# A change to a kernel

A Trainium2 kernel in raw Bass. Each change is traced through the code before it is run; then its result is given, and at the end why.

## The inputs

From the reference program:

~~~python
D_MODEL = 1024
BATCH = 1
SEQ = 256
DEPTH = 2
GRID_W = 64
N_Q_HEADS = 8
N_KV_HEADS = 2
HEAD_DIM = 64
Q_BLOCK = 128
ROPE_THETA = 10000.0
ATTN_WIDTH = N_Q_HEADS * HEAD_DIM
KV_WIDTH = N_KV_HEADS * HEAD_DIM
SGU_GROUPS = 8
SGU_WIDTH = 512
SGU_GROUP_DIM = SGU_WIDTH // SGU_GROUPS
SGU_CHUNK = 128
Q_END = ATTN_WIDTH
K_END = Q_END + KV_WIDTH
V_END = K_END + KV_WIDTH
Z_END = V_END + 2 * SGU_WIDTH
GA_END = Z_END + D_MODEL
IN_COLS = GA_END + D_MODEL
N_EXPERTS = 64
TOP_K = 8
N_GROUPS = 8
TOPK_GROUPS = 4
EXPERT_FF = 256
SHARED_FF = 256
ROUTED_SCALE = 2.5
MOE_BLOCK = 128
ALPHA = (2 * DEPTH) ** 0.25
BETA = (8 * DEPTH) ** -0.25
CTX_LEN = 256
N_MIXERS = 2
N_ATT = (DEPTH + 1) // 2
N_RWKV = DEPTH // 2
ATT_Q_HEADS = D_MODEL // HEAD_DIM
ATT_KV_HEADS = ATT_Q_HEADS // 4
ATT_GROUP = ATT_Q_HEADS // ATT_KV_HEADS
WINDOW = 128
BLOCK = 128
ROPE_BASE = 10000.0
RWKV_HEADS = D_MODEL // HEAD_DIM
DECAY_LORA = 64
ICLR_LORA = 64
GATE_LORA = 128
D_FF = 4 * D_MODEL
def setup_inputs(seed=0):
    out = dict(first_inputs(seed))
    for name, value in second_inputs(seed + 1).items():
        if name != "x":
            out[name + "_2"] = value
    return out
def setup_inputs(seed=0):
    import zlib
    import numpy as np
    out = dict(_drawn_inputs(seed))
    spreads = {}
    factors = {'q_scale': 8.0,
     'k_scale': 8.0,
     'sgu_ln_g': 8.0,
     'sgu_ln_b': 8.0,
     'b_spatial': 8.0,
     'w_branch_a': 2.785,
     'att_q_gain_2': 8.0,
     'att_k_gain_2': 8.0,
     'att_sink_2': 8.0,
     'rwkv_w1_2': 5.009,
     'rwkv_w2_2': 4.826,
     'rwkv_gn_g_2': 2.769,
     'rwkv_gn_b_2': 28.036}
    for name, (base, spread) in spreads.items():
        noise = np.random.default_rng([zlib.crc32(name.encode()), seed]).standard_normal(out[name].shape)
        drawn = base * np.exp(spread * noise) if base else spread * noise
        out[name] = jnp.asarray(drawn.astype(out[name].dtype))
    for name, factor in factors.items():
        out[name] = (out[name] * factor).astype(out[name].dtype)
    return out
~~~

## The kernel

This version passes the check below. Parts that the changes do not touch are left out, as marked.

~~~python
import math
from itertools import chain, groupby
from contextlib import ExitStack
import numpy as np
import concourse.bass as bass
from concourse import mybir
from concourse.alu_op_type import AluOpType as ALU
ACT = mybir.ActivationFunctionType
F32 = mybir.dt.float32
F32R = mybir.dt.float32r
AX = mybir.AxisListType.X
ALPHA = 4.0 ** 0.25
NRING = 5
# ... lines 14 to 21 left out
NQ = NR // 2
# ... lines 23 to 34 left out
ARENA = 35144
# ... lines 36 to 45 left out
        self.sem, self.at, self.n = sem, at, 0
    def __call__(self, key=None, by=1):
# ... lines 48 to 57 left out
        self.tiles, self.of = tiles, {}
        self.restart()
    def restart(self):
        self.freed, self.turn, self.among = [() for _ in self.tiles], 0, range(8)
    def take(self, key, *freed):
        i = self.among[self.turn % len(self.among)]
        self.turn += 1
        return self.hold(i, key, *freed)
    def hold(self, i, key, *freed):
        old, self.freed[i], self.of[key] = self.freed[i], freed, self.tiles[i]
        return self.tiles[i], old
class Slots:
    def __init__(self, tiles, places, landed):
        self.places, self.tiles, self.landed, self.of, self.at = places, tiles, landed, {}, {}
        self.restart()
    def restart(self):
        self.used, self.turn, self.size = [() for _ in self.tiles], 0, NRING
    def take(self, key, used):
        i = self.turn % self.size
        self.turn = i + 1
        old, self.used[i], self.of[key], self.at[key] = self.used[i], used, self.tiles[i], self.places[i]
        return i, self.tiles[i], old
# ... lines 80 to 88 left out
class ScalarSteps:
    def __init__(self, e, done):
        self.e, self.done = e, done
    def act(self, out, in_, func, key=None, bias=0.0, scale=1.0, accum=None):
        more = {} if accum is None else {"accum_out": accum}
        self.e.wait_ge(*self.done.now())
        self.e.activation(out, in_, func, bias=bias, scale=scale, **more).then_inc(*self.done(key))
    def cp(self, out, in_, key=None):
        self.act(out, in_, ACT.Copy, key)
    def fma(self, out, in_, scale, bias, key=None):
        self.act(out, in_, ACT.Identity, key, bias=bias, scale=scale)
class VectorSteps:
    def __init__(self, e, done):
        self.e, self.done = e, done
    def tt(self, out, a, b, op, key=None):
        self.e.wait_ge(*self.done.now())
        self.e.tensor_tensor(out, a, b, op).then_inc(*self.done(key))
    def stt(self, out, a, s, b, op0, op1, key=None):
        self.e.wait_ge(*self.done.now())
        self.e.scalar_tensor_tensor(out, a, s, b, op0, op1).then_inc(*self.done(key))
    def ts(self, out, a, s1, s2, op0, op1, key=None):
        more = (s1, None, op0) if op1 is None else (s1, s2, op0, op1)
        self.e.wait_ge(*self.done.now())
        self.e.tensor_scalar(out, a, *more).then_inc(*self.done(key))
    def fma(self, out, in_, scale, bias, key=None):
        self.ts(out, in_, scale, bias, ALU.mult, ALU.add, key)
    def red(self, out, a, op, key=None):
        self.e.wait_ge(*self.done.now())
        self.e.tensor_reduce(out, a, AX, op).then_inc(*self.done(key))
    def rcp(self, out, a, key=None):
        self.e.wait_ge(*self.done.now())
        self.e.reciprocal(out, a).then_inc(*self.done(key))
    def cp(self, out, a, key=None):
        self.e.wait_ge(*self.done.now())
        self.e.tensor_copy(out, a).then_inc(*self.done(key))
    def ms(self, out, value, key=None):
        self.e.wait_ge(*self.done.now())
        self.e.memset(out, value).then_inc(*self.done(key))
    def top8(self, out, a, key=None):
        self.e.wait_ge(*self.done.now())
        self.e.max(out, a).then_inc(*self.done(key))
    def drop8(self, out, vals, a, imm, key=None):
        self.e.wait_ge(*self.done.now())
        self.e.match_replace(out, vals, a, imm).then_inc(*self.done(key))
    def bns(self, out, a, key=None):
        self.e.wait_ge(*self.done.now())
        self.e.bn_stats(out, a).then_inc(*self.done(key))
    def bna(self, out, a, key=None):
        self.e.wait_ge(*self.done.now())
        self.e.bn_aggr(out, a).then_inc(*self.done(key))
    def scan(self, out, a, b, key=None):
        self.e.wait_ge(*self.done.now())
        self.e.tensor_tensor_scan(out, a, b, 0.0, ALU.mult, ALU.add).then_inc(*self.done(key))
def bc(a, dim, n):
    dims = [list(d) for d in a.ap]
    dims.insert(dim, [0, n])
    return bass.AP(a.tensor, a.offset, dims)
# ... lines 146 to 148 left out
    ins = None
    for i, (a, b) in enumerate(pairs):
        ins = pe.matmul(out, a, b, start=start and i == 0, stop=stop and i == len(pairs) - 1)
    return ins
def program(nc, D, out):
    ctx = ExitStack()
    with ctx:
        def sb(name, n):
            return ctx.enter_context(nc.sbuf_tensor(name, [128, n], F32))
        at = Values()
# ... lines 159 to 165 left out
        XS = sb("XS", 2048)
# ... lines 167 to 170 left out
        epsg = sb("epsg", 1)
# ... lines 172 to 182 left out
        psum = Banks([ctx.enter_context(nc.psum_tensor(f"ps{i}", [128, 512], F32)) for i in range(8)])
# ... lines 184 to 187 left out
        made = signal("pe_made")
        acted = signal("act_did")
        formed = signal("dve_did")
        filled = signal("pool_did")
# ... lines 192 to 198 stand in the diff
        VO = D["voff"]
        rw, rb, ltri, tri = (routing[:, i:j] for i, j in ((0, 512), (512, 576), (576, 640), (640, 832)))
        gate = [gates[:, 0:1024], gates[:, 1024:2048]]
        cr = condr[:, :].rearrange("p (k c) -> p k c", k=8)
        mv2 = mod2[:, :].rearrange("p (l v k s) -> p l v k s", l=2, v=6, k=8)
        XC = gates
        X = [XS[:, :].rearrange("p (k t) -> p k t", k=8), XC[:, :].rearrange("p (k t) -> p k t", k=8)]
        scanm = rw
        head_tables = routing[:, 512:832]
        head_one = [head_tables[:, 32 * h:32 * h + 32] for h in range(2)]
        head_two = [head_tables[:, 64 + 128 * h:192 + 128 * h] for h in range(2)]
        def vec(name, n=8):
            o = VO[name]
            return vecs[:, o:o + n]
        def keep_warm(pe, b, n):
            for _ in range(n):
                pe.matmul(b[:, 0:256], ident[:, :], condr[:, 0:256], start=True, stop=True)
        def carve(o, *sizes, end=ARENA):
            parts = []
            for n in sizes:
                parts.append(arena[:, o:o + n])
                o += n
            assert o <= end, o
            return parts
        def load(sp, key, used, src, parts=None, also=()):
# ... lines 224 to 231 left out
        def freed(pe, old):
            for key in old:
                reach(pe, *at[key])
        def reach(pe, sem, n):
            if reached.get(sem, 0) < n:
                pe.wait_ge(sem, n)
                reached[sem] = n
# ... lines 239 to 698 left out
        M = MixerMemory()
# ... lines 700 to 981 left out
        ACC = 4
# ... lines 983 to 1002 left out
        def rounds(l):
            for p in range(-1, NR):
                Q = (p + 3) // 2 if p % 2 else (p + 2) // 2
# ... lines 1006 to 1540 left out
        def add_gated(do, l, which, mt, b, nseg, key):
            for s in range(nseg):
                x = X[s][:, mt, :]
                do.stt(x, b[:, s * 256:s * 256 + 256], mv2[:, l, 3 * which + 2, mt, s:s + 1], x, ALU.mult, ALU.add,
                       key if s == nseg - 1 else None)
        def v8(a):
            return a.rearrange("p (k t) -> p k t", k=8)
        PRODUCTS = (1, 2, 6, 7, 5, 3, 4)
        FREES = {1: "t1", 2: "c11", 3: "c12", 4: "c21", 5: "c22", 6: "u2", 7: "u3"}
# ... lines 1550 to 1593 left out
        MLP = [MlpMemory(2), MlpMemory(1)]
# ... lines 1595 to 1762 left out
        def mlp_pool(pool, l, before):
            do = VectorSteps(pool, filled)
            pool.wait_ge(*at[*before])
            for i in range(16):
                sums_pool(pool, do, l, i)
# ... lines 1768 to 1870 left out
        OUT_AT = [(i, x) for i in range(10, 14) for x in range(2)]
# ... lines 1872 to 1894 left out
        B = AttentionMemory()
# ... lines 1896 to 1926 left out
        def turning_pe(pe, s, src, warm=0):
# ... lines 1928 to 2032 left out
        def attention_dve(dve, pump):
# ... lines 2034 to 2079 left out
            def context_added(i, x):
                if (i, x) in OUT_AT:
                    mt = OUT_AT.index((i, x))
                    x = X[1][:, mt, :]
                    dve.wait_ge(*at["attended", mt, 1])
                    do.stt(x, psum.of["attended", mt, 1][:, 0:256], mv2[:, 0, 2, mt, 1:2], x, ALU.mult, ALU.add,
                           ("attention added", mt, "context"))
            attend_dve(dve, pump, b_heads(), context_added)
            for mt in range(8):
# ... lines 2089 to 2094 stand in the diff
                    0, *[2048] * 7, 512, 512, 1088, 128, 8)
                self.base = 7 * 2048 + 1024 + 1088 + 128 + 8
                self.r, self.k, self.kk, self.b = (v8(a) for a in (r, k_, kk, b_))
# ... lines 2098 to 2110 left out
                self.Y = self.sg
                self.kd = v8(kd)
# ... lines 2113 to 2123 stand in the diff
                return self.vraw[:, i * 512 + c * 128:i * 512 + c * 128 + 128]
        R = ScanMemory()
# ... lines 2126 to 2143 left out
        def rwkv_pool(pool):
            ended(pool, ("mlp", 0), "pe", "act", "dve")
            pool.dma_start(R.cs, D["scan_c"]).then_inc(*tables["scan"](None, 16))
            pool.dma_start(R.bo, D["blockones"]).then_inc(*tables["scan"](None, 16))
            pool.dma_start(head_tables, D["heads"]).then_inc(*tables["scan"]("scan", 16))
            pool.wait_ge(*at["scan"])
            for s in (1, 0):
# ... lines 2151 to 2156 stand in the diff
                    next(second)
# ... lines 2158 to 2195 left out
        def features_pe(pe, s):
# ... lines 2197 to 2231 left out
            for k in range(8):
                ins = head_sum(pe, b, k, R.xx)
# ... lines 2234 to 2240 stand in the diff
                    b, old = psum.take(("gate low", d), ("gate low out", d))
# ... lines 2242 to 2244 left out
                    group(pe, b[:, 0:256], [(w[:, k, :], R.xg[:, k, :]) for k in range(8)]).then_inc(*made(("gate low", d)))
                for d in range(2):
# ... lines 2247 to 2249 left out
                    for q in range(4):
                        b, old = psum.take(("gate up", d, q), ("gate up out", d, q))
                        freed(pe, old)
                        for c in range(2):
                            mt = 2 * q + c
                            ins = pe.matmul(b[:, c * 256:c * 256 + 256], w[:, mt * 128:mt * 128 + 128], R.SG[d], start=True,
                                            stop=True)
                        ins.then_inc(*made(("gate up", d, q)))
# ... lines 2258 to 2264 stand in the diff
                freed(pe, old)
            keep_warm(pe, psum.of[key, "spread", 0], warm)
            reach(pe, *at[ready])
            for h in range(2):
                for j in range(4):
                    ins = pe.matmul(psum.of[key, "spread", j][:, h * 256:h * 256 + 256], head_two[h][32 * j:32 * j + 32, :],
                                    rows[32 * j:32 * j + 32, :], start=True, stop=True)
                    if h:
                        ins.then_inc(*made((key, "spread", j)))
        def spread_dve(dve, do, key, dst, done=None):
            for j in range(4):
                dve.wait_ge(*at[key, "spread", j])
                do.tt(dst[:, j:8:4, :], dst[:, j:8:4, :], psum.of[key, "spread", j][:, :].rearrange("p (c t) -> p c t", c=2),
                      ALU.mult, (key, "spread out", j))
        def sums_pe(pe, key, src, ready):
            reach(pe, *at["scan"])
            reach(pe, *at[ready])
            for q in range(4):
                b, old = psum.take((key, q), (key, "out", q))
                freed(pe, old)
                for c in range(2):
                    ins = pe.matmul(b[:, c * 256:c * 256 + 256], R.bo, src[:, 2 * q + c, :], start=True, stop=True)
                ins.then_inc(*made((key, q)))
        def features_act(act, s, before):
            do, key = ScalarSteps(act, acted), ("scan", s)
# ... lines 2290 to 2328 left out
        def decays_dve(dve, s, d):
            do, sg = VectorSteps(dve, formed), R.sg[d].rearrange("p k t -> p (k t)")
# ... lines 2331 to 2337 stand in the diff
            m = {0: 0, 1: 3, 2: 1, 3: 2, 4: 4, 5: 5}[m]
            for k in ks:
# ... lines 2340 to 2372 left out
            do, key = VectorSteps(dve, formed), ("scan", s)
# ... lines 2374 to 2398 left out
        def chunks(d):
            return range(4) if d == 0 else range(3, -1, -1)
        def in_turn(s, first, second, beside=()):
            beside, late = iter(beside), 2 * s
            for i in range(8):
                next(beside, None)
                if i >= late:
                    next(first)
            for _ in beside:
                pass
            for _ in range(late):
                next(first)
            ways = [first, second]
            while ways:
                for w in list(ways):
                    if next(w, "over") == "over":
                        ways.remove(w)
        def steps(s, d):
            order = list(chunks(d))
            for j, c in enumerate(order):
                if j:
                    z = "z", s, d, order[j - 1]
                else:
                    z = ("z", "start", d) if s == 1 else ("z", 1, d, order[-1])
                yield j, c, z, order[j + 1] if j < 3 else None
# ... lines 2424 to 2433 left out
        def scan_pe(pe, s, d):
            m, ne = SB[d], 2 if s == 0 else 1
            Z = R.Z[d]
            def bank(key, *freed_by):
                b, old = psum.take(key, *freed_by)
                freed(pe, old)
                return v8(b[:, :])
# ... lines 2441 to 2452 left out
            def turned_square(b, i, src):
                return pe.transpose(b[:, i::4, :], src, ident[:, :])
# ... lines 2455 to 2470 left out
            def read(y, G, away):
                for a, o in each_head():
                    k, i = seat(a, o)
                    r = other(k) if away else k
                    yield pe.matmul(y[a // 4][o, a % 4, :], m.VU[a // 4][r, i, :], G[r, i, 1, :],
                                    start=not away and a % 4 == 0, stop=away and a % 4 == 3)
# ... lines 2477 to 2486 left out
            def to_state(dz):
                for a, o in each_head():
                    _, i = seat(a, o)
                    yield pe.matmul(dz[o, a, :], m.BKN[a // 4][:, i, :], m.VU[a // 4][:, i, :], start=True, stop=True)
            def alternate(*ways):
# ... lines 2492 to 2498 stand in the diff
                reach(pe, *at[key("b")])
                reach(pe, *at[key("k")])
                banks = []
                for h in range(2):
# ... lines 2503 to 2511 left out
                        halves_ = [b[:, x:x + 256].rearrange("p (a e t) -> p a e t", a=4, e=1) for x in (0, 256)]
# ... lines 2513 to 2523 stand in the diff
                reach(pe, *at[key("first")])
                xn, = alternate(turned(xn, m.GL[0]))
# ... lines 2526 to 2582 left out
                last, = alternate(heads(b, m.GL[1], m.U1, cross=True))
                last.then_inc(*made(key("w")))
                yield
                if s == 0:
                    y = two_banks("y")
                    last, = alternate(read(y, m.GK, False))
                    last.then_inc(*made(key("y values")))
                b = bank(key("u"), key("u out", 0), key("u out", 1))
                reach(pe, *at[key("w out")])
                last, = alternate(heads(b, m.Xt, m.T, cross=True))
                last.then_inc(*made(key("u")))
                if s == 0:
                    reach(pe, *at[key("y values")])
# ... lines 2596 to 2607 stand in the diff
                    last.then_inc(*made(key("y")))
                yield
        def scan_act(act, s, d):
            do, m = ScalarSteps(act, acted), SB[d]
            def bank(key):
                return v8(psum.of[key][:, :])
            def out(dst, key):
                act.wait_ge(*at[key])
# ... lines 2616 to 2621 stand in the diff
                    act.wait_ge(*at["k", s, d, chunks(d)[j - 1]])
# ... lines 2623 to 2625 left out
                if d == 0:
                    if j:
                        act.wait_ge(*at["ar", s, d, chunks(d)[j - 1]])
# ... lines 2629 to 2633 left out
            for j, c, _, after in steps(s, d):
                def key(*what):
                    return what[0], s, d, c, *what[1:]
                if j == 0:
                    decays(0, c)
# ... lines 2639 to 2646 stand in the diff
                    if (s, d, j) == (0, 0, 2):
                        act.wait_ge(*at["rk", lev])
                        for k in (2 * lev - 2, 2 * lev - 1):
                            do.act(R.bonus[:, k, :], R.bonus[:, k, :], ACT.Copy, ("bonus part", lev) if k % 2 else None,
                                   scale=vec("r_k")[:, k:k + 1])
                    if lev == 4:
                        act.wait_ge(*at[key("vn")])
                        if after is not None:
# ... lines 2655 to 2660 stand in the diff
                    if lev < 4:
                        out(m.Xn, key("xn", lev))
# ... lines 2663 to 2668 stand in the diff
                out(m.U1, key("u1"))
                yield
# ... lines 2671 to 2686 stand in the diff
            def bank(key):
                return v8(psum.of[key][:, :])
            def from_the_end(c):
                sums = R.sg[d][:, :, c * 64:c * 64 + 64]
                do.tt(m.Ep[:, :, 1:65], bc(sums[:, :, 63], 2, 64), sums, ALU.subtract)
                do.cp(m.Ep[:, :, 0], sums[:, :, 63], ("from the end", s, d, c))
            def scaled(j, c):
                t = slice(c * 64, c * 64 + 64)
                if j:
                    dve.wait_ge(*at["y state" if s == 0 else "t", s, d, chunks(d)[j - 1]])
                dve.wait_ge(*at["decays", s, d, c])
# ... lines 2698 to 2703 left out
            for j, c, z, after in steps(s, d):
                def key(*what):
                    return what[0], s, d, c, *what[1:]
# ... lines 2707 to 2733 left out
                for lev in range(1, 5):
# ... lines 2735 to 2739 left out
                    if (s, d, j) == (0, 0, 3):
                        q = lev - 1
                        dve.wait_ge(*at["wide out", 0, 2, 3])
                        dve.wait_ge(*at["bonus", q])
# ... lines 2744 to 2749 left out
                dve.wait_ge(*at[key("w")])
# ... lines 2751 to 2765 stand in the diff
            def grown(j, c):
                t = slice(c * 64, c * 64 + 64)
                if j:
                    pool.wait_ge(*at["bkn", s, d, chunks(d)[j - 1], 1])
                pool.wait_ge(*at["inverse", s, d, c])
# ... lines 2771 to 2774 left out
            for j, c, z, after in steps(s, d):
                def key(*what):
                    return what[0], s, d, c, *what[1:]
# ... lines 2778 to 2786 left out
                for lev in range(1, 5):
# ... lines 2788 to 2792 left out
                    if (s, d, j) == (0, 0, 1):
# ... lines 2794 to 2804 stand in the diff
                next(ahead, None)
                yield
# ... lines 2807 to 2810 left out
        def ahead_pe(pe):
# ... lines 2812 to 2848 left out
        def ahead_dve(dve):
# ... lines 2850 to 2872 left out
            for q in range(4):
                f = slice(2 * q, 2 * q + 2)
                do.stt(xx[:, f, :], xx[:, f, :], 0.5, h[:, f, :], ALU.mult, ALU.subtract, ("shifted", 0) if q == 3 else None)
                yield
# ... lines 2877 to 2976 stand in the diff
            sp.dma_start(cond[:, :], D["cond"]).then_inc(*tables["cond"]("cond", 16))
# ... lines 2978 to 3029 left out
        def pool(gp):
            gp.memset(ident[:, :], 0.0).then_inc(*filled("zeros"))
            gp.wait_ge(*at["zeros"])
            gp.affine_select(out=ident[:, :], in_=ident[:, :], compare_op=ALU.not_equal, fill=1.0, base=0,
                             pattern=[[-1, 128]], channel_multiplier=1).then_inc(*filled("ident"))
            gp.dma_start(ltri, D["ltri"].partition_broadcast(128)).then_inc(*tables["ltri"]("ltri", 16))
            gp.dma_start(tri, D["tri"]).then_inc(*tables["tri"]("tri", 16))
            gp.wait_ge(*at["mod piece", 4 * FROM[0] - 1])
# ... lines 3038 to 3043 left out
            gate_bias(gp, 1, 5)
            moe_pool(gp, 1)
# ... lines 3046 to 3052 stand in the diff
        for engine in (sync, tensor, scalar, vector, pool):
            engine(rehearsal)
        at.counting = False
# ... lines 3056 to 3076 left out
    return np.stack([f(a[l]) for l in range(a.shape[0])])
def layout(I):
    I = {k: np.asarray(v) for k, v in I.items()}
    A = {}
# ... lines 3081 to 3137 left out
    order = np.zeros((128, 353), np.float32)
    later = sorted(range(len(FIRST), 64), key=lambda e: (-CAPS[e], e))
    order[:, list(range(len(FIRST))) + later] = np.arange(64)
    bias = 63.0 - np.arange(64)
    bias[list(FIRST)] = 2.0 ** 20 * (len(FIRST) - np.arange(len(FIRST)))
# ... lines 3143 to 3148 left out
    row, col = (t // 64 - 2).astype(np.float32), (t % 64 - 32).astype(np.float32)
# ... lines 3150 to 3157 left out
def layout2(I):
    A = {}
# ... lines 3160 to 3181 left out
    ar, ac = (t // 64).astype(np.float32)[:, None] * inv, (t % 64).astype(np.float32)[:, None] * inv
# ... lines 3183 to 3187 left out
    A["mask"] = np.ascontiguousarray(m.reshape(2, 128, 256).transpose(1, 0, 2)).reshape(128, 512)
    p = np.arange(128)
# ... lines 3190 to 3195 stand in the diff
    def half(m_):
        same = i[:, None] // (2 * m_) == i[None, :] // (2 * m_)
# ... lines 3198 to 3202 left out
    parts.append(np.tile(np.eye(64, dtype=np.float32), (2, 1)))
# ... lines 3204 to 3210 left out
    D, given = {}, {}
    for name, a in arrays.items():
        D[name] = nc.dram_tensor("in_" + name, a.shape, F32, kind="ExternalInput").ap()
# ... lines 3214 to 3219 left out
~~~

## The check

Each version is built for the chip and then run in the instruction-level simulator with its race detector on. The run must end, and the outputs must be finite and agree with the reference within bounds. A version can fail by a data race, a semaphore race, a deadlock, NaN or inf, wrong values, a read of memory that it has not written, or a refusal by the build. The simulator fills memory that was never written with NaN and refuses most reads of bytes that still belong to an earlier tile.

## Change 1, to the kernel above

~~~diff
--- before.py
+++ after.py
@@ -192,7 +192,7 @@
         out_landed = signal("out_landed")
         tables = {name: signal("s_" + name) for name in
                   ("vecs", "cond", "ltri", "tri", "x", "router", "gate_bias_2", "gate_bias_5", "mixer", "moe", "attention",
-                   "scan", "order")}
+                   "scan", "order", "gained")}
         place = [ARENA + (NRING - 1 - i) * 2048 for i in range(NRING + NEXTRA)]
         tiles = [arena[:, o:o + 2048] for o in place]
         weights = Slots(tiles, place, [signal(f"landed{i}") for i in range(NRING + NEXTRA)])
@@ -2089,6 +2089,8 @@
                 dve.wait_ge(*at["attended", mt, 0])
                 add_gated(do, 0, 0, mt, psum.of["attended", mt, 0], 1, ("attention added", mt))
             end("attention", "dve", formed)
+        READS = (0, 0, 256), (1, 64, 256), (1, 0, 64)
+        READ_AT = 3, 1, 0
         class ScanMemory:
             def __init__(self):
                 r, k_, kk, b_, sg0, sg1, vT, z0, z1, self.cs, self.bo, self.kvec = carve(
@@ -2113,11 +2115,17 @@
                 self.SG = s0, s1
                 self.rec, self.mix0 = v8(tiles[3]), v8(tiles[4])
                 self.G = [self.r, v8(tiles[4])]
-                self.tq, self.var = zip(*[carve(self.base + d * 9240, 2048, 512) for d in range(2)])
-                self.tq, self.var = [v8(a) for a in self.tq], [a[:, 0:256] for a in self.var]
+                tq0, var0, tq1, var1 = carve(self.base, 2048, 256, 1536, 192)
+                tq2, var2 = carve(self.base + 8600, 512, 64)
+                self.tq, self.var = [v8(a) for a in (tq0, tq1, tq2)], [var0, var1, var2]
+                self.shared = self.b
+                self.gained = [scanm[:, 128 * h:128 * h + 128] for h in range(2)]
                 self.bonus = X[1]
             def dst_of(self, s, k):
                 return self.h[:, k, :]
+            def read(self, r, ks):
+                d, t0, t1 = READS[r]
+                return self.Y[d][:, ks, t0:t1]
             def values(self, q):
                 return self.vT[:, q // 2, q % 2 * 2:q % 2 * 2 + 2, :, :]
             def both_values(self, i, c):
@@ -2151,6 +2159,7 @@
                 ended(pool, ("features", s), "pe", "act", "dve")
                 second = scan_pool(pool, s, 1)
                 in_turn(s, scan_pool(pool, s, 0), second, chain(range(6), opening(second, 1)))
+            gated_pool(pool)
         def between(beside, second, n):
             for i, _ in enumerate(beside):
                 if i == n:
@@ -2234,7 +2243,7 @@
             ins.then_inc(*made(("kk sums", s)))
             for d in lora("w", R.mixed[2], 3, 128, R.low[0], 2):
                 if d == 0:
-                    spread_pe(pe, ("kk", s), R.rows, ("kk inverse", s), 0)
+                    spread_pe(pe, ("kk", s), R.rows, ("kk inverse", s), 0 if s else 7)
             if s == 0:
                 for d in range(2):
                     w = weights.of["g1", d][:, 0:1024].rearrange("p (k c) -> p k c", k=8)
@@ -2258,7 +2267,7 @@
             end(("features", s), "pe", made)
         def head_sum(pe, b, k, src):
             j, h = 32 * (k % 4), k // 4
-            return pe.matmul(b[j:j + 32, 0:256], head_one[h], src[:, k, :], start=h == 0, stop=h == 1)
+            return pe.matmul(b[j:j + 32, 0:src.shape[2]], head_one[h], src[:, k, :], start=h == 0, stop=h == 1)
         def spread_pe(pe, key, rows, ready, warm=0):
             for j in range(4):
                 _, old = psum.take((key, "spread", j), (key, "spread out", j))
@@ -2331,7 +2340,7 @@
             dve.wait_ge(*at["up w out", s, d, 7])
             for q in range(4):
                 f = slice(q * 512, q * 512 + 512)
-                do.scan(sg[:, f], scanm, sg[:, f])
+                do.scan(sg[:, f], scanm, sg[:, f], ("decays summed", s, d) if q == 3 else None)
                 yield
         def mix(do, s, m, dst, ks=range(8)):
             mu = vec(f"mu{m}")
@@ -2492,7 +2501,8 @@
                 for ends in zip(*ways):
                     pass
                 return ends
-            for j, c, z, _ in steps(s, d):
+            for j, c, z, after in steps(s, d):
+                carried = s == 1 or after is not None
                 def key(*what):
                     return what[0], s, d, c, *what[1:]
                 reach(pe, *at[key("ar")])
@@ -2513,11 +2523,12 @@
                     banks.append(halves_)
                 pairs(banks)
                 yield
-                turns = [bank(key("bkn", h), key("bkn out", h)) for h in range(2)]
-                for h in range(2):
-                    for a in range(4 * h, 4 * h + 4):
-                        ins = turned_square(turns[h], a % 4, m.BK[:, a, :, :])
-                    ins.then_inc(*made(key("bkn", h)))
+                if carried:
+                    turns = [bank(key("bkn", h), key("bkn out", h)) for h in range(2)]
+                    for h in range(2):
+                        for a in range(4 * h, 4 * h + 4):
+                            ins = turned_square(turns[h], a % 4, m.BK[:, a, :, :])
+                        ins.then_inc(*made(key("bkn", h)))
                 yield
                 xn = bank(key("xn", 0), key("xn out", 0))
                 xt = bank(key("xt", 0), key("xt out", 0))
@@ -2596,12 +2607,14 @@
                     last, = alternate(read_state(y))
                     last.then_inc(*made(key("y state")))
                 yield
-                dz = bank(key("dz"), key("dz out"))
                 for h in range(2):
                     reach(pe, *at[key("u out", h)])
-                    reach(pe, *at[key("bkn out", h)])
-                last, = alternate(to_state(dz))
-                last.then_inc(*made(key("dz")))
+                if carried:
+                    dz = bank(key("dz"), key("dz out"))
+                    for h in range(2):
+                        reach(pe, *at[key("bkn out", h)])
+                    last, = alternate(to_state(dz))
+                    last.then_inc(*made(key("dz")))
                 if s == 0:
                     reach(pe, *at[key("y state")])
                     last, = alternate(read(y, m.GB, True))
@@ -2616,6 +2629,11 @@
                 do.cp(dst, bank(key), (key[0] + " out", *key[1:]))
             def half_of(key):
                 return psum.of[key][:, 0:256].rearrange("p (a t) -> p a t", a=4)
+            def shifted_bonus(q):
+                act.wait_ge(*at["bonus", "out", q])
+                for k in (2 * q, 2 * q + 1):
+                    do.act(R.bonus[:, k, :], R.bonus[:, k, :], ACT.Identity, ("bonus shifted", q) if k % 2 else None,
+                           bias=vec("gn_b")[:, k:k + 1])
             def decays(j, c):
                 sums = R.sg[d][:, :, c * 64:c * 64 + 64]
                 if j:
@@ -2639,8 +2657,9 @@
                     if d:
                         yield
                 yield
-                for h in range(2):
-                    out(m.BKN[h], key("bkn", h))
+                if s == 1 or after is not None:
+                    for h in range(2):
+                        out(m.BKN[h], key("bkn", h))
                 yield
                 yield
                 for lev in range(1, 5):
@@ -2655,6 +2674,8 @@
                             act.wait_ge(*at["k", s, d, after])
                         for h, o in enumerate((slice(0, 64), slice(64, 128))):
                             do.cp(m.VU[h][o], bank(key("vn"))[o], key("vn out") if h else None)
+                    if (s, d, j) == (0, 0, 3) and lev > 1:
+                        shifted_bonus(lev - 2)
                     if lev == 2 and after is not None:
                         decays(j + 1, after)
                     yield
@@ -2663,6 +2684,8 @@
                     out(m.Xt, key("xt", lev))
                     yield
                 act.wait_ge(*at[key("t")])
+                if (s, d, j) == (0, 0, 3):
+                    shifted_bonus(3)
                 for h in range(2):
                     do.cp(m.T[:, 4 * h:4 * h + 4, :], half_of(key("t", h)), key("t out", h))
                 yield
@@ -2671,16 +2694,13 @@
                 yield
                 act.wait_ge(*at[key("u")])
                 do.cp(m.VU[1][0:64], bank(key("u"))[0:64], key("u out", 1))
+                if (s, d, j) == (0, 1, 3):
+                    do.cp(m.VU[0][64:128], bank(key("u"))[64:128], key("u out", 0))
                 yield
                 if s == 0:
                     act.wait_ge(*at[key("y")])
                     for h in range(2):
                         do.cp(R.Y[d][:, 4 * h:4 * h + 4, c * 64:c * 64 + 64], half_of(key("y", h)), key("y out", h))
-                    if (d, j) == (0, 3):
-                        act.wait_ge(*at["bonus", "out", 3])
-                        for k in range(8):
-                            do.act(R.bonus[:, k, :], R.bonus[:, k, :], ACT.Identity, "bonus done" if k == 7 else None,
-                                   bias=vec("gn_b")[:, k:k + 1])
                 yield
         def scan_dve(dve, s, d):
             do, m, ne = VectorSteps(dve, formed), SB[d], 2 if s == 0 else 1
@@ -2751,15 +2771,17 @@
                 dve.wait_ge(*at[key("t out", 1)])
                 do.tt(m.T, m.T, bank(key("w")), ALU.add, key("w out"))
                 yield
-                dve.wait_ge(*at[key("u")])
-                do.cp(m.VU[0][64:128], bank(key("u"))[64:128], key("u out", 0))
+                if (s, d, j) != (0, 1, 3):
+                    dve.wait_ge(*at[key("u")])
+                    do.cp(m.VU[0][64:128], bank(key("u"))[64:128], key("u out", 0))
                 yield
                 if after is not None:
                     scaled(j + 1, after)
-                dve.wait_ge(*at[key("dz")])
-                do.tt(R.Z[d], R.Z[d], bank(key("dz")), ALU.add, key("dz out"))
-                dve.wait_ge(*at[key("pc")])
-                do.tt(R.Z[d], R.Z[d], bc(m.pc[j % 2], 2, 64), ALU.mult, key("z"))
+                if s == 1 or after is not None:
+                    dve.wait_ge(*at[key("dz")])
+                    do.tt(R.Z[d], R.Z[d], bank(key("dz")), ALU.add, key("dz out"))
+                    dve.wait_ge(*at[key("pc")])
+                    do.tt(R.Z[d], R.Z[d], bc(m.pc[j % 2], 2, 64), ALU.mult, key("z"))
                 yield
         def scan_pool(pool, s, d):
             do, m = VectorSteps(pool, filled), SB[d]
@@ -2794,11 +2816,21 @@
                         pool.wait_ge(*at["gate low", 1])
                         do.tt(R.bonus[:, 2 * lev - 2:2 * lev, :], R.rec[:, 2 * lev - 2:2 * lev, :], R.k[:, 2 * lev - 2:2 * lev, :],
                               ALU.mult, ("rk", lev))
+                    if (s, d, j) == (0, 0, 3):
+                        f = slice(2 * lev - 2, 2 * lev)
+                        for e in range(2):
+                            pool.wait_ge(*at["gate up out", e, 3])
+                        do.tt(R.shared[:, f, :], R.G[0][:, f, :], R.G[1][:, f, :], ALU.add)
                     yield
                 yield
                 yield
-                yield
-                yield
+                for q in range(2):
+                    if (s, d, j) == (0, 0, 3):
+                        for i in (2 * q, 2 * q + 1):
+                            f = slice(2 * i, 2 * i + 2)
+                            pool.wait_ge(*at["bonus shifted", i])
+                            do.tt(R.shared[:, f, :], R.shared[:, f, :], R.bonus[:, f, :], ALU.mult, ("gated bonus", i))
+                    yield
                 yield
         def with_ahead(scan, ahead):
             for _ in scan:
@@ -2877,100 +2909,209 @@
             for k in range(8):
                 do.stt(R.mix0[:, k, :], xx[:, k, :], vec("mu0")[:, k:k + 1], h[:, k, :], ALU.mult, ALU.add, ("mix", 0, 0, k))
                 yield
-        def read_pe(pe, d):
-            sums_pe(pe, ("mean", d), R.Y[d], ("y out", 0, d, chunks(d)[-1], 1))
-            yield
-            b, old = psum.take(("var sums", d), ("var root", d))
+        def per_bank(r):
+            return 8 if r == 2 else 2
+        def banked(r, b, w):
+            n = READS[r][2] - READS[r][1]
+            return b[:, 0:w * n].rearrange("p (k t) -> p k t", k=w)
+        def bank_at(seat, key, *freed_by):
+            return psum.take(key, *freed_by) if seat is None else psum.hold((psum.turn + seat) % 8, key, *freed_by)
+        def mean_pe(pe, r, qs, seat=None):
+            w = per_bank(r)
+            reach(pe, *at["y out", 0, READS[r][0], READ_AT[r], 1])
+            for q in qs:
+                b, old = bank_at(seat, ("mean", r, q), ("centred", r, q))
+                freed(pe, old)
+                for c in range(w):
+                    ins = pe.matmul(banked(r, b, w)[:, c, :], R.bo, R.read(r, w * q + c), start=True, stop=True)
+                ins.then_inc(*made(("mean", r, q)))
+        def centred_dve(dve, do, r, qs):
+            w = per_bank(r)
+            for q in qs:
+                y = R.read(r, slice(w * q, w * q + w))
+                dve.wait_ge(*at["mean", r, q])
+                do.stt(y, banked(r, psum.of["mean", r, q], w), -1.0 / 64, y, ALU.mult, ALU.add, ("centred", r, q))
+        def squares_act(act, do, r, qs):
+            w = per_bank(r)
+            for q in qs:
+                f = slice(w * q, w * q + w)
+                act.wait_ge(*at["centred", r, q])
+                do.act(R.tq[r][:, f, :], R.read(r, f), ACT.Square, ("square", r, q))
+        def variance_pe(pe, r, seat=None):
+            b, old = bank_at(seat, ("var sums", r), ("var root", r))
             freed(pe, old)
             for k in range(8):
-                if k % 2 == 0:
-                    reach(pe, *at["square", d, k // 2])
-                ins = head_sum(pe, b, k, R.tq[d])
-            ins.then_inc(*made(("var sums", d)))
+                if k % per_bank(r) == 0:
+                    reach(pe, *at["square", r, k // per_bank(r)])
+                ins = head_sum(pe, b, k, R.tq[r])
+            ins.then_inc(*made(("var sums", r)))
+        def root_act(act, do, r):
+            act.wait_ge(*at["var sums", r])
+            do.act(R.var[r], banked(r, psum.of["var sums", r], 1)[:, 0, :], ACT.Sqrt, ("var root", r), bias=epsg[:, 0:1],
+                   scale=1.0 / 64)
+        def inverse_dve(dve, do, r):
+            dve.wait_ge(*at["var root", r])
+            do.rcp(R.var[r], R.var[r], ("var inverse", r))
+        def factors_pe(pe, r, seat=None):
+            for j in range(4):
+                _, old = bank_at(None if seat is None else seat + j, ("factors", r, j), ("factored", r, j))
+                freed(pe, old)
+            reach(pe, *at["gained"])
+            reach(pe, *at["var inverse", r])
+            for h in range(2):
+                for j in range(4):
+                    ins = pe.matmul(banked(r, psum.of["factors", r, j], 2)[:, h, :], R.gained[h][32 * j:32 * j + 32, :],
+                                    R.var[r][32 * j:32 * j + 32, :], start=True, stop=True)
+                    if h:
+                        ins.then_inc(*made(("factors", r, j)))
+        def scaled_dve(dve, do, r):
+            for j in range(4):
+                y = R.read(r, slice(j, 8, 4))
+                dve.wait_ge(*at["factors", r, j])
+                do.tt(y, y, banked(r, psum.of["factors", r, j], 2), ALU.mult, ("factored", r, j))
+        def gated_dve(do, r):
+            d, t0, t1 = READS[r]
+            y = R.read(r, slice(0, 8))
+            do.tt(y, y, R.G[d][:, :, t0:t1], ALU.mult, ("gate used", r))
+            do.tt(y, y, R.shared[:, :, t0:t1], ALU.add)
+        def read_pe(pe):
+            mean_pe(pe, 1, range(4))
             yield
-            spread_pe(pe, ("var", d), R.var[d], ("var inverse", d), 4 * d)
+            for h in range(2):
+                mean_pe(pe, 0, (2 * h, 2 * h + 1))
+                yield
+            for r in (1, 0):
+                variance_pe(pe, r)
+                yield
+            for r in (1, 0):
+                factors_pe(pe, r)
+                yield
+        def read_act(act):
+            do = ScalarSteps(act, acted)
+            act.wait_ge(*at["mean", 1, 0])
+            do.act(R.var[0][:, 0:1], epsg[:, 0:1], ACT.Sqrt)
             yield
-        def read_act(act, d):
-            do = ScalarSteps(act, acted)
-            for q in range(4):
-                act.wait_ge(*at[("mean", d), "out", q])
-                do.act(R.tq[d][:, 2 * q:2 * q + 2, :], R.Y[d][:, 2 * q:2 * q + 2, :], ACT.Square, ("square", d, q))
+            squares_act(act, do, 1, range(4))
             yield
-            act.wait_ge(*at["var sums", d])
-            do.act(R.var[d], psum.of["var sums", d][:, 0:256], ACT.Sqrt, ("var root", d), bias=epsg[:, 0:1], scale=1.0 / 64)
+            for h in range(2):
+                squares_act(act, do, 0, (2 * h, 2 * h + 1))
+                yield
+            for r in (1, 0):
+                root_act(act, do, r)
+                yield
+        def read_dve(dve):
+            do = VectorSteps(dve, formed)
+            centred_dve(dve, do, 1, range(4))
             yield
+            for h in range(2):
+                centred_dve(dve, do, 0, (2 * h, 2 * h + 1))
+                yield
             yield
-        def read_dve(dve, d):
-            do, Yd = VectorSteps(dve, formed), R.Y[d]
-            for q in range(4):
-                dve.wait_ge(*at[("mean", d), q])
-                do.stt(Yd[:, 2 * q:2 * q + 2, :], psum.of[("mean", d), q][:, :].rearrange("p (c t) -> p c t", c=2), -1.0 / 64,
-                       Yd[:, 2 * q:2 * q + 2, :], ALU.mult, ALU.add, (("mean", d), "out", q))
+            for r in (1, 0):
+                inverse_dve(dve, do, r)
+                yield
+            for i in range(4):
+                dve.wait_ge(*at["gated bonus", i])
+            scaled_dve(dve, do, 1)
             yield
-            dve.wait_ge(*at["var root", d])
-            do.rcp(R.var[d], R.var[d], ("var inverse", d))
+            scaled_dve(dve, do, 0)
+            gated_dve(do, 1)
             yield
-            spread_dve(dve, do, ("var", d), Yd)
-            dve.wait_ge(*at["bonus done"])
-            for k in range(8):
-                do.stt(Yd[:, k, :], Yd[:, k, :], vec("gn_g")[:, k:k + 1], R.bonus[:, k, :], ALU.mult, ALU.add)
-            dve.wait_ge(*at["gate up out", d, 3])
-            do.tt(Yd, Yd, R.G[d], ALU.mult, ("gate used", d))
-            yield
+        def gated_pool(pool):
+            do = VectorSteps(pool, filled)
+            for j in range(4):
+                f = slice(j, 8, 4)
+                pool.wait_ge(*at["factored", 0, j])
+                do.tt(R.Y[0][:, f, :], R.Y[0][:, f, :], R.G[0][:, f, :], ALU.mult, ("gated half", j))
+        def output_pe(pe, mt, part, ks):
+            i, c = mt // 2, mt % 2
+            t = (slice(64, 256), slice(0, 64))[part]
+            w = weights.of["rw_o", i].rearrange("p (k c) -> p k c", k=8)
+            reach(pe, *at["rw_o", i])
+            if part:
+                b = psum.of["read out", i]
+                reach(pe, *at["read out begun", 2 * i + 1])
+            elif c == 0:
+                b, old = bank_at((6, 7, 0, 1)[i], ("read out", i), ("read out added", 2 * i + 1))
+                freed(pe, old)
+            else:
+                b = psum.of["read out", i]
+            for n, k in enumerate(ks):
+                reach(pe, *at["both", part, 0 if part else k % 4])
+                ins = pe.matmul(b[:, c * 256 + t.start:c * 256 + t.stop], w[:, k, c * 128:c * 128 + 128], R.Y[0][:, k, t],
+                                start=n == 0, stop=n == 7)
+            ins.then_inc(*made(("read out", mt) if part else ("read out half", mt)))
+        def both_dve(do, part, ks, t, key):
+            do.tt(R.Y[0][:, ks, t], R.Y[0][:, ks, t], R.Y[1][:, ks, t], ALU.add, ("both", part, key))
+        def output_added(dve, do, mt, part):
+            t = (slice(64, 256), slice(0, 64))[part]
+            x, o = X[0][:, mt, t], mt % 2 * 256
+            dve.wait_ge(*at["read out" if part else "read out half", mt // 2 * 2 + 1])
+            do.stt(x, psum.of["read out", mt // 2][:, o + t.start:o + t.stop], mv2[:, 1, 2, mt, 0:1], x, ALU.mult, ALU.add,
+                   ("read out added" if part else "read out begun", mt))
         def rwkv_sp(sp):
             features_sp(sp, 1)
             features_sp(sp, 0)
+            sp.wait_ge(*at["decays summed", 0, 1])
+            sp.dma_start(scanm[:, 0:256], D["gained_heads"]).then_inc(*tables["gained"]("gained", 16))
             for i in range(4):
+                if i == 3:
+                    weights.size, weights.turn = 4, 3
+                    weights.used[3] = [("ar", 0, 1, 0), ("rk", 4)]
                 load(sp, ("rw_o", i), ("read out", 2 * i + 1), D["rw_o"][i])
-            weights.size = NRING
-            for d in range(2):
-                weights.used[3 + d] = [("gate used", 1)]
+            weights.size, weights.turn = NRING, 4
+            weights.used[4] = [("gate used", 2)]
         def rwkv_pe(pe):
             for s in (1, 0):
                 features_pe(pe, s)
-                in_turn(s, *(chain(scan_pe(pe, s, d), read_pe(pe, d)) if s == 0 else with_ahead(scan_pe(pe, s, d), ahead_pe(pe) if d == 0 else iter(()))
-                             for d in range(2)),
-                        wide_pe(pe, s, 2, R.mixed[3]))
+                ways = [chain(scan_pe(pe, s, 0), read_pe(pe)) if s == 0 else with_ahead(scan_pe(pe, s, 0), ahead_pe(pe)),
+                        scan_pe(pe, s, 1)]
+                in_turn(s, *ways, wide_pe(pe, s, 2, R.mixed[3]))
                 end(("scan", s), "pe", made)
-            for i in range(4):
-                w = weights.of["rw_o", i].rearrange("p (k c) -> p k c", k=8)
-                reach(pe, *at["rw_o", i])
-                for c in range(2):
-                    b, old = psum.take(("read out", 2 * i + c), ("read out added", 2 * i + c))
-                    freed(pe, old)
-                    if i == c == 0:
-                        keep_warm(pe, b, 10)
-                    for k in range(8):
-                        if i == c == 0 and k % 2 == 0:
-                            reach(pe, *at["both", k // 2])
-                        ins = pe.matmul(b[:, 0:256], w[:, k, c * 128:c * 128 + 128], R.Y[0][:, k, :], start=k == 0, stop=k == 7)
-                    ins.then_inc(*made(("read out", 2 * i + c)))
+            order = 0, 4, 1, 5, 2, 6, 3, 7
+            mean_pe(pe, 2, [0], 0)
+            output_pe(pe, 0, 0, order)
+            variance_pe(pe, 2, 1)
+            output_pe(pe, 1, 0, order)
+            factors_pe(pe, 2, 2)
+            for mt in range(2, 8):
+                output_pe(pe, mt, 0, order)
+            for mt in range(8):
+                output_pe(pe, mt, 1, order)
+            psum.turn += 2
             end("read out", "pe", made)
         def rwkv_act(act):
             do = ScalarSteps(act, acted)
             for s, before in ((1, ("mlp", 0)), (0, ("scan", 1))):
                 features_act(act, s, before)
                 ended(act, ("features", s), "pe", "dve")
-                ways = [chain(scan_act(act, s, d), read_act(act, d)) if s == 0 else
-                        with_ahead(scan_act(act, s, d), ahead_act(act) if d == 0 else iter(())) for d in range(2)]
+                ways = [chain(scan_act(act, s, 0), read_act(act)) if s == 0 else with_ahead(scan_act(act, s, 0), ahead_act(act)),
+                        scan_act(act, s, 1)]
                 in_turn(s, *ways, between(values_act(act, s), ways[1], 5))
                 end(("scan", s), "act", acted)
+            squares_act(act, do, 2, [0])
+            root_act(act, do, 2)
             end("read out", "act", acted)
         def rwkv_dve(dve):
             do = VectorSteps(dve, formed)
             for s, before in ((1, ("mlp", 0)), (0, ("scan", 1))):
                 features_dve(dve, s, before)
                 ended(dve, ("features", s), "pe", "act")
-                ways = [chain(scan_dve(dve, s, d), read_dve(dve, d)) if s == 0 else
-                        with_ahead(scan_dve(dve, s, d), ahead_dve(dve) if d == 0 else iter(())) for d in range(2)]
+                ways = [chain(scan_dve(dve, s, 0), read_dve(dve)) if s == 0 else with_ahead(scan_dve(dve, s, 0), ahead_dve(dve)),
+                        scan_dve(dve, s, 1)]
                 in_turn(s, *ways, chain(decays_dve(dve, s, 1), opening(ways[1], 3)))
                 end(("scan", s), "dve", formed)
-            for q in range(4):
-                f = slice(2 * q, 2 * q + 2)
-                do.tt(R.Y[0][:, f, :], R.Y[0][:, f, :], R.Y[1][:, f, :], ALU.add, ("both", q))
-            for mt in range(8):
-                dve.wait_ge(*at["read out", mt])
-                add_gated(do, 1, 0, mt, psum.of["read out", mt], 1, ("read out added", mt))
+            for j in range(4):
+                dve.wait_ge(*at["gated half", j])
+                both_dve(do, 0, slice(j, 8, 4), slice(64, 256), j)
+            centred_dve(dve, do, 2, [0])
+            inverse_dve(dve, do, 2)
+            scaled_dve(dve, do, 2)
+            gated_dve(do, 2)
+            both_dve(do, 1, slice(0, 8), slice(0, 64), 0)
+            for part in range(2):
+                for mt in range(8):
+                    output_added(dve, do, mt, part)
             end("read out", "dve", formed)
         def sync(sp):
             sp.dma_start(vecs[:, :], D["vecs"]).then_inc(*tables["vecs"]("vecs", 16))
@@ -3046,7 +3187,7 @@
             attention_pool(gp)
             mlp_pool(gp, 0, ("attended", 1, 0))
             rwkv_pool(gp)
-            mlp_pool(gp, 1, ("read out", 1))
+            mlp_pool(gp, 1, ("read out half", 1))
             rows_pool(gp)
         rehearsal = Rehearsal()
         weights.fresh = None
@@ -3190,6 +3331,9 @@
     one = [np.arange(32)[None, :] % 4 == 2 * h + p[:, None] // 64 for h in range(2)]
     two = [p[:, None] % 32 == 2 * h + p[None, :] // 64 for h in range(2)]
     A["heads"] = np.concatenate([*one, *two], 1).astype(np.float32)
+    gain = np.asarray(I["rwkv_gn_g_2"][0]).reshape(2, 4, 128)
+    A["gained_heads"] = np.concatenate(
+        [np.where(two[h], gain[h][p // 32], np.float32(0.0)) for h in range(2)], 1).astype(np.float32)
     A["blockones"] = np.kron(np.eye(2), np.ones((64, 64))).astype(np.float32)
     i = np.arange(64)
     up, inc = (i[:, None] < i[None, :]).astype(np.float32), (i[:, None] <= i[None, :]).astype(np.float32)
~~~

### Trace

Step 1, the hunks in order.
- A semaphore `gained` is added. READS splits the read-out into r=0 (d=0, t 0..256), r=1 (d=1, t 64..256) and r=2 (d=1, t 0..64).
- ScanMemory: `tq` and `var` get three entries, `shared` aliases `self.b`, and `gained` aliases `scanm[:, 0:256]`.
- `gated_pool` is appended to the Pool program; the kk warm-up count changes; `head_sum` takes its width from `src`.
- The last scan of `decays_dve` gets a key.
- For s=0, last chunk, `bkn`, `dz` and the Z update go away on PE, Act and DVE. The `u` copy for (0,1,3) moves to Act.
- Pool forms `shared` there.
- The read-out is rewritten, output projection in two column parts, `rw_o` 3 in slot 3. `mlp_pool` waits on `("read out half", 1)`.
- A table `gained_heads` is added on the host.

Step 2, space. `base` = 14336+1024+1088+128+8 = 16584. `carve(base, 2048, 256, 1536, 192)` ends at 20616. `tq2`, `var2` run from 25184 to 25760, under ARENA 35144. The old stride of 9240 puts all of it below base+9240 = 25824. Sizes fit: 8*256, 8*192 and 8*64 for `tq`, and 256, 192, 64 for `var`.

Step 3. Is that memory dead when Act writes it? The first write is the dummy Sqrt into `var[0]`, after `act.wait_ge(*at["mean", 1, 0])`. That matmul follows all of `scan_pe(0, 0)`; PE waited on `w out`, `u out` and `y state` before its last products, and matmuls complete in program order. DVE's last d=0 writes (`m.T`, `VU`) were thus waited for. The exact SB layout is left out; the printed users are closed.

Step 4, removed work. `carried` is false only for s=0, j=3. PE skips `bkn` and `dz`, Act skips the BKN copies under the same condition, and DVE skips `dz` and `pc`. Pool's printed wait on `bkn` names the previous chunk, j-1 ≤ 2, which still exists. Z is read by `read_state` before and nobody reads it after s=0, since s runs 1 then 0. Each yield stays, so the lockstep is kept.

Step 5, the moved copy. DVE skips it for (0,1,3); Act writes `VU[0][64:128]` with key `("u out", 0)` after its `u` wait. PE reaches `u out` for both h. One writer, one key.

Step 6. `shared = self.b` is written in (0,0,3) at each level. Does direction 1 still need b? With s=0, `late` is 0, so the first way runs 8 yields ahead. Act waits on `at["k", s, d, after]` at lev 4, so `grown` of the next chunk must be issued by then. The Pool tail has 5 yields after the level loop. Taking two yields a level and three before gives 16 a chunk: d=0 at index 3 or 4 of j=3 meets d=1 near index 11 or 12 of j=2, past its lev 4. With one yield a level (12 a chunk) index 3 meets 7, again past the loop. `grown` itself is left out; the order on Pool rests on `done.now()` waits.

Step 7, the Pool wait for `gate up out` at (0,0,3). Could it deadlock? `features_pe` took eight gate-up banks, so the rotation makes later scan takes wait for these keys. They are met long before j=3.

Step 8, the bonus chain. DVE issues `("bonus","out",q)` at lev q+1. Act shifts q = lev-2 for lev 2..4, then q=3 after the levels. Pool multiplies 0,1 then 2,3 in its tail. DVE waits on all four `gated bonus` before `scaled_dve(1)`. The chain goes forward only.

Step 9, algebra. The old form was the sum over d of (Y·inv·g + bonus)·G. The new form is Y·(inv·g)·G per direction plus (G0+G1)·bonus, added once over t 64..256 by r=1 and 0..64 by r=2. In `gained_heads`, row p of half h carries gain block 4h + p//32, matching `head_sum` with k = 4h+j. `slice(j, 8, 4)` gives j and j+4, matching h=0 and h=1.

Step 10, the gained table. The DMA waits on `decays summed` (0,1), after d=0's scans on DVE, as the d=1 sequence runs beside the later scan. `factors_pe` reaches `gained` at 16. It touches columns 0..256, while `head_tables` begins at 512.

Step 11, banks at the end. Seats: mean 0, sums 1, factors 2..5, outputs 6, 7, 0, 1. Output 2 waits for `centred 2 0`, output 3 for `var root 2`; `turn += 2` then starts at a factor bank. Widths are 384 or 512 columns, one bank.

Step 12, flags. Within a bank, c=0 finishes its eight matmuls before c=1 starts with `start`. The clear drops bits, not data, so the finished sums survive, as the Trainium skill's PSUM page states. Part 1 waits for `read out begun` 2i+1 and DVE reads only after `read out half` 2i+1 in part 0 and after `read out` 2i+1 in part 1, so PE and DVE never share a bank at once.

Step 13, a cycle at the tail? PE mean 2, output 0 (needs the four `both`), sums (needs Act squares after DVE centred), output 1, factors. DVE does the four `both`, centred, inverse, scaled, in that order. Each wait points to work already issued. Pool's `gated half` needs only `factored 0 j`.

Step 14, `rw_o` 3 in slot 3. `rec` is `tiles[3]`; the load waits on `ar` of the last d=1 chunk and `rk` 4. The d=0 `ar` comes eight yields earlier by the same generator. The next load uses slot 4 after `gate used` 2, the last read of G[1].

Step 15, the earlier `mlp_pool`. After `read out half` 1, `shared`, G, Y, `tq2` and `var2` still live. Where `sums_pool` writes is left out. This cannot be decided from printed lines. The odd offset 8600 for `tq2` keeps that late buffer away from the start of the region.

Step 16, weighing. No printed line yields a fault. The riskiest new access is the early write into `self.b`, closed as far as visible by the eight-yield lead and Act's `k` wait at lev 4. Remaining doubt is a data race between late read-out buffers and the unseen MLP writes. The forecast is a pass.

Verdict before the run: it passes the check (chance of passing: 69 in 100).

### Result

The version passed the check. It also gave the right result on a Trainium2 chip.

## Why change 1 passed

A near version failed with a data race:

~~~text
PsumBankConflict: PSUM bank conflict (core 0): PE WRITE(ps0) and the earlier PE WRITE(ps0) both use PSUM bank 0, partitions 0-31, and nothing orders them: the earlier instruction is PE instruction #14142 and engine PE is only synchronized with PE instructions through #14133. PSUM collision: two Tensor Engine matmuls from different row tiles (stationary operands at SBUF partitions 0 and 32, tiling mode 32x128) write the same PSUM bank quadrant (partitions 0-127 and 0-127) without ordering. The PE array runs different row tiles of one tiling mode concurrently; on trn2 this is NRT error 1004 (PSUM_COLLISION) at 4 or more fp32 columns per matmul and silently wrong sums at 1-2 columns.
[cut]
~~~

From that version to this one (the hunks that bear on the fault; one other is left out):

~~~diff
--- before.py
+++ after.py
@@ -2915,9 +2915,11 @@
             n = READS[r][2] - READS[r][1]
             return b[:, 0:w * n].rearrange("p (k t) -> p k t", k=w)
-        def mean_pe(pe, r, qs):
+        def bank_at(seat, key, *freed_by):
+            return psum.take(key, *freed_by) if seat is None else psum.hold((psum.turn + seat) % 8, key, *freed_by)
+        def mean_pe(pe, r, qs, seat=None):
             w = per_bank(r)
             reach(pe, *at["y out", 0, READS[r][0], READ_AT[r], 1])
             for q in qs:
-                b, old = psum.take(("mean", r, q), ("centred", r, q))
+                b, old = bank_at(seat, ("mean", r, q), ("centred", r, q))
                 freed(pe, old)
                 for c in range(w):
@@ -2951,8 +2953,7 @@
             dve.wait_ge(*at["var root", r])
             do.rcp(R.var[r], R.var[r], ("var inverse", r))
-        def factors_pe(pe, r):
-            n = 1 if r == 2 else 4
-            for j in range(n):
-                _, old = psum.take(("factors", r, j), ("factored", r, j))
+        def factors_pe(pe, r, seat=None):
+            for j in range(4):
+                _, old = bank_at(None if seat is None else seat + j, ("factors", r, j), ("factored", r, j))
                 freed(pe, old)
             reach(pe, *at["gained"])
@@ -2960,15 +2961,13 @@
             for h in range(2):
                 for j in range(4):
-                    b = banked(r, psum.of["factors", r, j % n], 8 // n)
-                    ins = pe.matmul(b[:, 4 * h + j if r == 2 else h, :], R.gained[h][32 * j:32 * j + 32, :],
+                    ins = pe.matmul(banked(r, psum.of["factors", r, j], 2)[:, h, :], R.gained[h][32 * j:32 * j + 32, :],
                                     R.var[r][32 * j:32 * j + 32, :], start=True, stop=True)
-                    if h and (n == 4 or j == 3):
-                        ins.then_inc(*made(("factors", r, j % n)))
+                    if h:
+                        ins.then_inc(*made(("factors", r, j)))
         def scaled_dve(dve, do, r):
-            n = 1 if r == 2 else 4
-            for j in range(n):
-                y = R.read(r, slice(j, 8, n))
+            for j in range(4):
+                y = R.read(r, slice(j, 8, 4))
                 dve.wait_ge(*at["factors", r, j])
-                do.tt(y, y, banked(r, psum.of["factors", r, j], 8 // n), ALU.mult, ("factored", r, j))
+                do.tt(y, y, banked(r, psum.of["factors", r, j], 2), ALU.mult, ("factored", r, j))
         def gated_dve(do, r):
             d, t0, t1 = READS[r]
@@ -3034,5 +3033,5 @@
                 reach(pe, *at["read out begun", 2 * i + 1])
             elif c == 0:
-                b, old = psum.take(("read out", i), ("read out added", 2 * i + 1))
+                b, old = bank_at((6, 7, 0, 1)[i], ("read out", i), ("read out added", 2 * i + 1))
                 freed(pe, old)
             else:
@@ -3071,13 +3070,14 @@
                 end(("scan", s), "pe", made)
             order = 0, 4, 1, 5, 2, 6, 3, 7
-            mean_pe(pe, 2, [0])
+            mean_pe(pe, 2, [0], 0)
             output_pe(pe, 0, 0, order)
-            variance_pe(pe, 2)
+            variance_pe(pe, 2, 1)
             output_pe(pe, 1, 0, order)
-            factors_pe(pe, 2)
+            factors_pe(pe, 2, 2)
             for mt in range(2, 8):
                 output_pe(pe, mt, 0, order)
             for mt in range(8):
                 output_pe(pe, mt, 1, order)
+            psum.turn += 2
             end("read out", "pe", made)
         def rwkv_act(act):
~~~

The place most easily broken is `factors_pe` for r=2. Its stationary operand `R.gained[h][32 * j:32 * j + 32, :]` starts at partition 0, 32, 64 or 96, so the four j are four row tiles. The PE array runs these concurrently. The PSUM page and the message both forbid two row tiles to write one bank quadrant unordered.

The near version had `n = 1 if r == 2 else 4` and wrote `psum.of["factors", r, j % n]`, so all four j went into one bank with no wait between them. The message's pair, at partitions 0 and 32 in `ps0`, is likely j=0 and j=1 there. Their disjoint columns, 64 each, do not help.

This version calls `bank_at(None if seat is None else seat + j, ...)` with seat 2, so j uses seats 2, 3, 4 and 5 modulo 8. Within one bank, h=0 and h=1 share the row tile `32 * j`, and matmuls complete in program order. The outputs take seats 6, 7, 0 and 1, away from the factor banks; reused seats 0 and 1 are guarded by `freed(pe, old)` on `centred` and `var root`. The r=1 and r=0 calls already used four banks. The version also gave the right result on a chip.

The trace in hindsight. The forecast was right. Step 11 came closest, listing "factors 2..5", but no step asked about row tiles, so the real hazard was passed over rather than closed.

Step 11 is false in "Widths are 384 or 512 columns": at the end, mean and outputs use 512, each factor bank 2*64 = 128, and the variance sums 64.

Step 15 is false in counting `tq2` as still live after `read out half` 1: PE issues `variance_pe(pe, 2, 1)`, its last reader, before `output_pe(pe, 1, 0, order)`, and matmuls complete in program order. `var2` is still live then.

Step 6 assumed yield counts and the place of `grown`, which are left out. Step 15 left open the early `mlp_pool`, and guessed the purpose of offset 8600. The simulator found no race there on this run; the purpose of the offset stays unsettled.

To carry over. When small matmuls of one tiling mode whose stationary operands start at different 32-partition rows are packed or moved between PSUM banks, check that each row tile keeps its own bank quadrant or that a wait or an explicit drain separates them; disjoint columns are not enough.
